# A change to a kernel

A Trainium2 kernel in raw Bass. Each change is traced through the code before it is run; then its result is given, and at the end why.

## The inputs

From the reference program:

~~~python
D_MODEL = 1024
BATCH = 1
SEQ = 512
DEPTH = 2
N_A_LAYERS = DEPTH // 2
N_B_LAYERS = DEPTH - N_A_LAYERS
D_SSM = D_MODEL
SSM_GROUP = 16
N_GROUPS = D_SSM // SSM_GROUP
STATE = 64
N_HEADS = 16
HEAD_DIM = 64
D_ATT = N_HEADS * HEAD_DIM
D_FF = 2816
CONV_W = 3
Q_BLOCK = 128
EPS = 1e-6
DT_MIN = 1e-3
DT_MAX = 1e-1
CTX_LEN = 256
GRID_W = 64
ROPE_BASE = 10000.0
GQA_HEADS = 8
GQA_KV_HEADS = 2
GQA_HEAD_DIM = 64
MLA_HEADS = 8
MLA_Q_RANK = 256
MLA_KV_RANK = 128
MLA_NOPE_DIM = 64
MLA_ROPE_DIM = 32
MLA_V_DIM = 64
ATTN_WIDTH = GQA_HEADS * GQA_HEAD_DIM + MLA_HEADS * MLA_V_DIM
ATTN_SPLITS = (GQA_HEADS * GQA_HEAD_DIM, GQA_KV_HEADS * GQA_HEAD_DIM, GQA_KV_HEADS * GQA_HEAD_DIM,
               MLA_Q_RANK, MLA_KV_RANK, MLA_ROPE_DIM, ATTN_WIDTH)
ATTN_IN = (GQA_HEADS + 2 * GQA_KV_HEADS) * GQA_HEAD_DIM + MLA_Q_RANK + MLA_KV_RANK + MLA_ROPE_DIM + ATTN_WIDTH
HY_WIDTH = D_MODEL
HY_ORDER = 2
HY_SHORT = 3
HY_BANDS = 16
HY_EMB = 1 + 2 * HY_BANDS
HY_FFN = 64
def setup_inputs(seed=0):
    out = dict(first_inputs(seed))
    for name, value in second_inputs(seed + 1).items():
        if name != "x":
            out[name + "_2"] = value
    return out
def setup_inputs(seed=0):
    import zlib
    import numpy as np
    out = dict(_drawn_inputs(seed))
    spreads = {}
    factors = {'norm_mix': 5.403,
     'norm_ffn': 2.794,
     'norm_kv': 5.363,
     'norm_final': 2.871,
     'ssm_a_re': 8.0,
     'ssm_b_re': 3.208,
     'ssm_b_im': 3.172,
     'ssm_c_re': 3.218,
     'ssm_c_im': 3.164,
     'ffn_conv_b': 8.0,
     'ctx_2': 3.129,
     'ada_b_2': 4.483,
     'norm_w_2': 4.952,
     'attn_q_norm_2': 8.0,
     'attn_k_norm_2': 8.0,
     'mla_q_norm_2': 8.0,
     'mla_kv_norm_2': 8.0,
     'hy_conv_b_2': 21.495,
     'hy_ffn_b1_2': 4.393,
     'hy_ffn_b2_2': 3.472,
     'hy_freq_2': 8.0}
    for name, (base, spread) in spreads.items():
        noise = np.random.default_rng([zlib.crc32(name.encode()), seed]).standard_normal(out[name].shape)
        drawn = base * np.exp(spread * noise) if base else spread * noise
        out[name] = __import__('jax').numpy.asarray(drawn.astype(out[name].dtype))
    for name, factor in factors.items():
        out[name] = (out[name] * factor).astype(out[name].dtype)
    return out
~~~

## The kernel

This version passes the check below. Parts that the changes do not touch are left out, as marked.

~~~python
from contextlib import ExitStack
import numpy as np
import concourse.bass as bass
from concourse import mybir
ALU = mybir.AluOpType
ACT = mybir.ActivationFunctionType
AX = mybir.AxisListType
F32 = mybir.dt.float32
F32R = mybir.dt.float32r
P = 128
D = 1024
KT = D // P
# ... lines 13 to 16 left out
FT = F // P
# ... lines 18 to 26 left out
HALF = KT * P
# ... lines 28 to 34 left out
ROUND = 12582912.0
PI_SAFE = 3.1415925
COLS = {}
_n = 0
for _name, _w in (("mix0", 8), ("mix1", 8), ("ffn0", 8), ("ffn1", 8), ("kv", 8), ("final", 8), ("nw0", 8),
                  ("nw1", 8), ("final2", 8), ("conv0", 4 * FT), ("conv1", 4 * FT), ("adab0", 24), ("adab1", 24),
                  ("qn", 1), ("kn", 1), ("mq", 2), ("mkv", 1), ("hyw", 72), ("hyb", 24), ("skip", 16),
                  ("c", 16), ("fw", 3)):
    COLS[_name] = _n
    _n += _w
NCOLS = _n
MATS = {n: i for i, n in enumerate(("ident", "ones", "negtri", "negones", "blk", "rope", "later"))}
def build(nc, A, out):
    ctx = ExitStack()
    with ctx:
        def sb(name, w):
            return ctx.enter_context(nc.sbuf_tensor(name, [P, w], F32))
        def sem(name):
            return ctx.enter_context(nc.semaphore(name))
        X = sb("X", KT * L)[:, :].rearrange("p (k t) -> p k t", k=KT)
        mats = sb("mats", len(MATS) * P)
        cols = sb("cols", NCOLS)
        sq = sb("sq", 4 * L)
        rms = sb("rms", L)
        scr = sb("scr", 4 * L)
        ada = sb("ada", 2 * 48)
        small = sb("small", 640)
        masks = ctx.enter_context(nc.sbuf_tensor("masks", [P, 2, P], mybir.dt.bfloat16))
        with nc.sbuf_tensor("Hb", [P, KT * L], F32) as Hb, nc.sbuf_tensor("ring", [P, SLOTS * PANEL], F32) as ring, \
                nc.sbuf_tensor("big", [P, BIG], F32) as big:
            pass
        with nc.sbuf_tensor("h_hi", [P, KT * L], F32R) as h_hi, nc.sbuf_tensor("raw", [P, 4 * HALF], F32) as raw, \
                nc.sbuf_tensor("h_lo", [P, KT * L], F32R) as h_lo, nc.sbuf_tensor("f_hi", [P, FT * L], F32R) as f_hi, \
                nc.sbuf_tensor("f_lo", [P, FT * L], F32R) as f_lo, nc.sbuf_tensor("w_hi", [P, 2 * HALF], F32R) as w_hi, \
                nc.sbuf_tensor("w_lo", [P, 2 * HALF], F32R) as w_lo, \
                nc.sbuf_tensor("ffn_buf", [P, BIG - 2 * FT * L - 4 * HALF], F32) as ffn_buf:
            pass
        with nc.sbuf_tensor("fore", [P, KT * L + SLOTS * PANEL + 26624], F32), \
                nc.sbuf_tensor("tail", [P, BIG - 26624], F32R) as tail:
            pass
        ctx.enter_context(nc.sbuf_tensor("rest", [P, KT * L + SLOTS * PANEL + BIG], F32))
        H = Hb[:, :].rearrange("p (k t) -> p k t", k=KT)
        psum = ctx.enter_context(nc.psum_tensor("psum", [P, 8, 512], F32))
        spec = nc.dram_tensor("spec", [2, 2, 2, P, 2048], F32, kind="Internal").ap()
        def mat(n):
            return mats[:, MATS[n] * P:(MATS[n] + 1) * P]
        def col(n, i=0, r=P):
            return cols[0:r, COLS[n] + i:COLS[n] + i + 1]
        bank_full = [sem(f"bank_full{b}") for b in range(8)]
        bank_free = [sem(f"bank_free{b}") for b in range(8)]
        slot_full = [sem(f"slot_full{s}") for s in range(SLOTS)]
        raw_full = [sem(f"raw_full{s}") for s in range(4)]
        S = {n: sem(n) for n in (
            "consts_in", "x_in0", "x_in1", "x_in2", "x_in3", "ssm_in", "sq_ready", "sq_used", "h_ready", "x_ready",
            "dve_step", "act_step", "pool_step", "ssm_par_act", "ba_ready", "pw_ready", "hid_one", "d_in", "ada_in0",
            "ada_in1", "w_hi", "w_lo", "w_read", "h_raw", "yt_hi", "h_hi", "h_lo", "gate_hi", "ada_step",
            "ada_sums", "masks_ready", "ca_ready", "bbz_ready", "x_states", "k_diag", "t_zero", "t_in", "t_in_pool",
# ... lines 92 to 98 stand in the diff
            "cols_in", "bc_in",
            "diag", "o2_part",
            "rope_in", "roped", "q_pe_in", "km_ready", "neg_max", "hid_in", "hid_ready", "dec_in", "absr", "abs_used", "abs_sum",
            "evod", "spec_out", "spec_in", "spec_read", "spec_used", "yw", "cs_ready",
            "zs_ready", "z_ready", "gate2", "out_done", "ctx_in", "dft_in", "result_out", "kpe_ready", "qkv_ready",
            "arg_ready", "w3_mixed", "first_ready", "larger")}
        freed, filled, last_release, tile = [0] * 8, [0] * 8, [None] * 8, {}
        turn = [0]
        def take(pe, key, bank=None, n=1, release=None):
            if bank is None:
                bank = turn[0] % 8
                turn[0] += 1
            for r in {last_release[b] for b in range(bank, bank + n)} - {None}:
                pe.wait_ge(*r)
            filled[bank] += 1
            if release is None:
                freed[bank] += 1
                release = (bank_free[bank], freed[bank])
            for b in range(bank, bank + n):
                last_release[b] = release
            assert key not in tile, key
            tile[key] = (bank, filled[bank], release)
            return psum[:, bank:bank + n, :] if n > 1 else psum[:, bank, :]
        def ps(key, n=1):
            b = tile[key][0]
            return psum[:, b:b + n, :] if n > 1 else psum[:, b, :]
        def full(key):
            return bank_full[tile[key][0]], tile[key][1]
        def free(key):
            return tile[key][2]
        def fills(ins, key):
            ins.then_inc(bank_full[tile[key][0]], 1)
        def frees(ins, key):
            ins.then_inc(bank_free[tile[key][0]], 1)
        slots_used, spectra_at = [SLOTS], []
        loads, occupant, loaded, ring_turn = [], [[] for _ in range(SLOTS)], [0] * SLOTS, [0]
        def panel(pe, src, kts, width=256):
            s = ring_turn[0] % slots_used[0]
            ring_turn[0] += 1
            loads.append([src, ring[:, s * PANEL:s * PANEL + kts * width], slot_full[s], occupant[s]])
            loaded[s] += 16
            pe.wait_ge(slot_full[s], loaded[s])
            return s, ring[:, s * PANEL:s * PANEL + kts * width].rearrange("p (k n) -> p k n", k=kts)
        def panel_done(s, after):
            occupant[s] = [after]
        half_width, half_read = [], []
        half_gate = {}
        half_first, raw_after = [0], [None] * 4
        def w_parts(n):
            w, q = half_width[n], n % 2
            if HALVES_AT["lat"] <= n < HALVES_AT["wo2"]:
                return f_lo[:, 8192 + HALF * q:8192 + HALF * q + w], w_hi[:, HALF * q:HALF * q + w]
            if HALVES_AT["wo2"] <= n < HALVES_AT["hy"]:
                at = (4096 + HALF * q, (6144, 0)[q])
            else:
                return [v[:, HALF * q:HALF * q + w] for v in (w_hi, w_lo)]
            return [f_hi[:, a:a + w] for a in at]
# ... lines 156 to 217 left out
        HHI, HLO = (h[:, :].rearrange("p (k t) -> p k t", k=KT) for h in (h_hi, h_lo))
        FHI = f_hi[:, :].rearrange("p (k t) -> p k t", k=FT)
        FLO_T = f_lo[:, :].rearrange("p (k t) -> p k t", k=FT)
        LATE_HI, LATE_LO = (f_lo[:, at:at + KT * L].rearrange("p (k t) -> p k t", k=KT) for at in (3072, 3072 + KT * L))
        H_PARTS = {"ffn0": (LATE_HI, LATE_LO), "kv": (LATE_HI, LATE_LO), "mix1": (HHI, HLO), "ffn1": (HHI, HLO),
                   "nw1": (HHI, HLO), "wo2": (HHI, HLO),
                   "wo3": ([f_hi[:, 4096 + k * L:4096 + (k + 1) * L] for k in range(KT)],
                           [f_hi[:, 8192 + k * L:8192 + (k + 1) * L] for k in range(6)] +
                           [f_lo[:, k * L:(k + 1) * L] for k in range(2)])}
        def flo(l, kk):
            if l or kk < 6:
                return FLO_T[:, kk, :]
            return (HHI, HLO)[(kk - 6) // KT][:, (kk - 6) % KT, :]
        ZR = scr[:, 0:2 * L].rearrange("p (k t) -> p k t", k=2)
        DOWN_R = scr[:, 2 * L:3 * L]
        R = rms[:, 0:L]
        R_COL = small[:, 584:588]
        CONVG = ffn_buf[:, 0:2 * L].rearrange("p (k t) -> p k t", k=2)
        SILU = ffn_buf[:, 2 * L:4 * L].rearrange("p (k t) -> p k t", k=2)
        ADA_UP = FT - 2
        ADA_UP1 = ADA_UP + KT
        ADA_DOWN = [range(ADA_UP + m, ADA_UP + m + 1) for m in range(KT)]
        ADA_ISSUE = [{2 * j: j for j in range(ADA_UP)} | {2 * FT + 3 * m + 2: ADA_UP + m for m in range(KT)},
                     {2 * (j - ADA_UP1): j for j in range(ADA_UP1, 48)}]
        def ada_beside_up(j):
            return j < ADA_UP or j >= ADA_UP1
        def ada_weights(j):
            v = (ffn_buf[:, 4 * L:4 * L + HALF], sq[:, 0:HALF])[j % 2] if ada_beside_up(j) else \
                ffn_buf[:, (j % 2) * HALF:(j % 2 + 1) * HALF]
            return v.rearrange("p (k n) -> p k n", k=KT)
        def ada_sums(j):
            v = sq[:, HALF:2 * HALF] if ada_beside_up(j) else ffn_buf[:, 2 * HALF:3 * HALF]
            return v.rearrange("p (s v n) -> p s v n", s=4, v=2)[:, j % 4, :, :]
        KS = f_hi[:, 0:8192].rearrange("p (h t) -> p h t", h=HEADS)
        K_REST = [v[:, k * L:(k + 1) * L] for v, n in ((f_hi[:, 8192:11264], 6), (f_lo[:, 0:2 * L], 2)) for k in range(n)]
        VT = bigv(8192, 4096).rearrange("p (s n) -> p s n", s=4)
        Q_LOW = [v[:, k * L:(k + 1) * L] for v, n in ((tail, 6), (f_lo[:, 2 * L:4 * L], 2)) for k in range(n)]
        Q_TWICE = [(LATE_HI, LATE_LO)[h % 2][:, h // 2, :] for h in range(HEADS)]
        KQ = [v[:, 3 * L:4 * L] for v in (scr, sq)]
        def half(h):
            return slice(64 * (h % 2), 64 * (h % 2) + 64)
        ZW = 1280
        ZAT = (0, 512, 1024, 896)
        LN_ = [scr[:, 0:ZW], sq[:, 0:ZW]]
        SPH, SPL = (h_lo[:, at:at + ZW] for at in (ZW, 2 * ZW))
        K_EARLY = ((0, 0), (0, 1), (0, 2), (0, 3), (1, 0), (1, 1))
        def z_of(h):
            return psum[:, 3 * (h % 2):3 * (h % 2) + 3, :]
        NEGTRI, NEGONES = (f_lo[:, at:at + P] for at in (4 * L, 4 * L + P))
        SP_PARTS = ((512, ZW), (0, 512))
        K_ALONE = [[f_lo[:, 2304 + i * P:2304 + (i + 1) * P] for i in range(4)],
                   [v[:, at + i * P:at + (i + 1) * P] for v, at in ((f_lo, 2816), (h_lo, 3840)) for i in range(2)]]
        WT = [Hb[:, 0:ZW], Hb[:, ZW:2 * ZW], Hb[:, 2 * ZW:3 * ZW], ring[:, 2 * PANEL:2 * PANEL + ZW]]
        HA = bigv(0, KT * LA).rearrange("p (k t) -> p k t", k=KT)
        XC = Hb[:, 0:KT * LC].rearrange("p (k t) -> p k t", k=KT)
        LAT_HI = [f_hi[:, 6144 + k * L:6144 + (k + 1) * L] for k in range(KT)]
        LAT_LO = [v[:, at:at + L] for v, at in [(f_hi, 10240), (f_hi, 10752)] + [(f_lo, k * L) for k in range(5)] +
                  [(f_lo, 7680)]]
        QM = bigv(0, 4096).rearrange("p (h t) -> p h t", h=8)
        KH, KL = (f_hi[:, at:at + 2 * LA].rearrange("p (h t) -> p h t", h=2) for at in (4096, 4096 + 2 * LA))
        QS = h_lo[:, :].rearrange("p (h t) -> p h t", h=8)
        Q_REST = w_hi[:, :].rearrange("p (k t) -> p k t", k=4)
        PR = [sq[:, 0:LA], sq[:, LA:2 * LA], bigv(4096 + 4 * LA, LA)]
        QA = Hb[:, 2048:4096].rearrange("p (k t) -> p k t", k=4)
        KM = bigv(7936, 8 * LA).rearrange("p (h t) -> p h t", h=8)
        G2 = bigv(14080, 4096).rearrange("p (k t) -> p k t", k=KT)
        VA = bigv(18176, 6 * P).rearrange("p (s n) -> p s n", s=6)
        VM = bigv(18944, 6 * L).rearrange("p (s n) -> p s n", s=6)
        PT = [bigv(22016 + LA * i, LA).rearrange("p (s n) -> p s n", s=6) for i in range(4)]
        DIAG = scr[:, 1024:2048].rearrange("p (b n) -> p b n", b=8)
        KA2 = bigv(25088, LA)
        CQ = bigv(25856, 2 * L).rearrange("p (k t) -> p k t", k=2)
        CKV = bigv(26880, LA)
        ROPE = bigv(27648, 4 * L).rearrange("p (a t) -> p a t", a=4)
        KPE = Hb[:, 0:LA]
        QPE = [Hb[:, 1024 + g * L:1024 + (g + 1) * L] for g in range(2)]
        Z0 = bigv(0, 4096).rearrange("p (k t) -> p k t", k=KT)
        Z1 = bigv(4096, 4096).rearrange("p (k t) -> p k t", k=KT)
        Z2 = bigv(8192, 4096).rearrange("p (k t) -> p k t", k=KT)
        ZT = sq[:, :].rearrange("p (s n) -> p s n", s=4)
        YW = bigv(12288, 4096).rearrange("p (f a n) -> p f a n", f=2, a=4)
        DFT = bigv(16384, 4096)
        FWDC = DFT[:, 0:1024].rearrange("p (s k) -> p s k", s=4)
        FWDS = DFT[:, 1024:2048].rearrange("p (s k) -> p s k", s=4)
        INVC = DFT[:, 2048:3072].rearrange("p (f t) -> p f t", f=2)
        INVS = DFT[:, 3072:4096].rearrange("p (f t) -> p f t", f=2)
        SPEC = bigv(20480, 2048)
        CS = scr[:, :].rearrange("p (a n) -> p a n", a=2)
        PD = bigv(26624, 2048)
        OCS = bigv(28672, 1024).rearrange("p (a n) -> p a n", a=2)
        SILU_G = (rms[:, 0:L], sq[:, 0:L])
        TURN_AT = {8: (0, 0), 11: (0, 1), 15: (1, 0), 19: (1, 1)}
        SPECTRUM_AT = {9: 0, 10: 1, 12: 2, 14: 3, 16: 4, 18: 5, 20: 6, 22: 7}
        BACK_AT = {13: (0, 0), 17: (0, 1), 21: (1, 0), 26: (1, 1)}
        SPEC_LOAD_AT = {t + 4: u + 1 for t, u in SPECTRUM_AT.items() if u < 7} | {9: 0}
        FE = [bigv(4096 * i, 4096).rearrange("p (d s n) -> p d s n", d=2, s=4) for i in range(2)]
        DEC = bigv(8192, 4096).rearrange("p (s n) -> p s n", s=4)
        FSUM = [sq[:, 512 * i:512 * i + 512] for i in range(2)]
        FAB = [scr[:, 1024 + 512 * i:1536 + 512 * i] for i in range(2)]
        SPO = bigv(20480, 2048)
        W3 = bigv(24576, 4096)
        FORTH = [W3[:, c:c + 512] for c in (0, 512, 2048, 2560)]
        BACKW = [W3[:, c:c + 512] for c in (1024, 1536, 3072, 3584)]
        APART = [bigv(12288 + 512 * u, 512) for u in range(4)]
        HID = (sq[:, 0:512], bigv(28672, 512))
        EMB = bigv(29184, 512)
        FIRST = [EMB[:, P * i:P * (i + 1)] for i in range(2)]
        ARG = sq[:, 512:1024]
        ODD_ABS = [bigv(14336 + 512 * i, 512) for i in range(2)]
        FILTERS = [(d, t) for t in range(4) for d in range(2)]
        INVN = small[:, 600:616]
        HID_BESIDE = (1, 4)
        def norm_src(name):
            if name == "ctx":
                return [XC[:, k, :] for k in range(KT)], LC, "ones", D
            if name[:2] == "q_":
                return [QA[:, int(name[2]), :]], L, "blk", HD
            if name == "kc":
                return [KA2[:, 0:LC]], LC, "blk", HD
            if name == "kl":
                return [KA2[:, LC:LA]], L, "blk", HD
            if name == "cq":
# ... lines 340 to 355 left out
        def _(pe):
# ... lines 357 to 558 left out
            def h_hi_wait(name):
                return lambda k: pe.wait_ge(S["h_hi"], SPLIT_AT[name] + k + 1)
# ... lines 561 to 606 left out
            for c in range(2):
                tiles = [take(pe, ("v", c, t)) for t in range(4)]
                for q in range(4):
                    hi, lo = half_panel(pe, A["kv_v"][4 * c + q][:, :], KT)
                    hi, lo = (w.rearrange("p k n -> p (k n)").rearrange("p (k n) -> p k n", k=2) for w in (hi, lo))
                    for t in range(4):
                        for k in range(2):
                            kk, tok = 2 * q + k, slice(t * P, (t + 1) * P)
# ... lines 615 to 700 left out
                if h < HEADS:
                    scores(h)
                if h >= 3:
                    values((h - 3) // 2, h % 2 == 0)
                if 1 <= h <= HEADS:
                    cumulate(h - 1)
            def o_wait(k):
                pe.wait_ge(*free(("o", k)))
            lin_split(lambda t: ("wo", t), A["attn_w_o"], 8, o_wait, o_wait, x_base=16, h=(LATE_HI, LATE_LO))
            ffn(1)
            leave_halves(full(("up1", 2 * FT - 1)))
            slots_used[0] = SLOTS
            norm("final")
            norm("nw0")
            norm("ctx")
            nh[0] += 8
            lat = lambda k: HA[:, k, LC:LA]
            lin("qa", A["in_q"], 2, lat, wait=h_wait, beside=lambda m: spread("ctx") if m == 1 else None)
            enter_halves([full(("down1", 7))])
            nh[0] += 8
            pe.wait_ge(S["h_ready"], nh[0] + 8)
            nh[0] += 8
            s, wp = panel(pe, A["in_kv"][0][:, :], KT)
            for seg, (a, b) in enumerate(((0, LC), (LC, LA))):
                key = ("ka", seg)
                o = take(pe, key)
                for k in range(KT):
                    i = pe.matmul(o[:, 0:b - a], wp[:, k, 0:P], HA[:, k, a:b], start=k == 0, stop=k == KT - 1)
                fills(i, key)
            for t2 in range(2):
                key = ("va", t2)
                o = take(pe, key)
                for t_ in range(3):
                    for k in range(KT):
                        t0 = (3 * t2 + t_) * P
                        i = pe.matmul(o[:, t_ * P:(t_ + 1) * P], HA[:, k, t0:t0 + P], wp[:, k, P:2 * P],
                                      start=k == 0, stop=k == KT - 1)
                fills(i, key)
                norm(SMALL_NORMS[t2])
            panel_done(s, full(key))
            lat_hi, lat_lo = (lambda k: pe.wait_ge(S["lat_hi"], k + 1)), (lambda k: pe.wait_ge(S["lat_lo"], k + 1))
            lin_split(lambda t: ("cq", t), A["in_cq"], 2, lat_hi, lat_lo, beside=lambda m: norm(SMALL_NORMS[2]) if m else None,
                      h=(LAT_HI, LAT_LO))
            s, wp = panel(pe, A["in_ckv"][0][:, :], KT, width=192)
            for seg, (a, b) in enumerate(((0, LC), (LC, LA))):
                for what, c0, c1, r0 in (("ckv", 0, P, 0), ("kpe", P, 192, 64)):
                    key = (what, seg)
                    o = take(pe, key)
                    for k in range(KT):
                        i = pe.matmul(o[r0:r0 + c1 - c0, 0:b - a], wp[:, k, c0:c1], HA[:, k, a:b], start=k == 0,
                                      stop=k == KT - 1)
                    fills(i, key)
                if seg == 0:
                    norm(SMALL_NORMS[3])
            panel_done(s, full(key))
            lin_split(lambda t: ("gate", t), A["in_gate"], 8, lat_hi, lat_lo,
                      beside=lambda m: norm(SMALL_NORMS[4 + m]) if m < 5 else None, h=(LAT_HI, LAT_LO))
# ... lines 758 to 764 stand in the diff
            s, wp = panel(pe, A["mla_w_uq"][0][:, :], 2, width=1024)
            def queries(key, c, bank):
                o = take(pe, key, bank=bank)
                for k in range(2):
                    i = pe.matmul(o, wp[:, k, c * P:(c + 1) * P], CQ[:, k, :], start=k == 0, stop=k == 1)
                fills(i, key)
            for t in range(4):
                queries(("qm", t), t, bank=(5, 6, 7, 0)[t])
            for g in range(2):
                queries(("qpe", g), 4 + g, bank=(5, 7)[g])
                queries(("qturn", g), 6 + g, bank=(6, 4)[g])
            panel_done(s, full(("qturn", 1)))
            s, wp = panel(pe, A["mla_w_ukv"][0][:, :], 1, width=1024)
            for t in range(4):
                for seg, (a, b) in enumerate(((0, LC), (LC, LA))):
                    key = ("km", t, seg)
                    o = take(pe, key, bank=seg + 2 * (t % 2))
                    fills(pe.matmul(o[:, 0:b - a], wp[:, 0, t * P:(t + 1) * P], CKV[:, a:b], start=True, stop=True), key)
            for t in range(6):
                key = ("vm", t)
                o = take(pe, key, bank=t % 4)
                fills(pe.matmul(o, CKV[:, t * P:(t + 1) * P], wp[:, 0, 512:1024], start=True, stop=True), key)
            panel_done(s, full(key))
            def sm_scores(n):
                h, qt = sm_head(n)
# ... lines 790 to 799 stand in the diff
                        pe.wait_ge(*free(("qm", t)))
                        for seg in range(2):
                            pe.wait_ge(*free(("km", t, seg)))
                    pe.wait_ge(S["km_ready"], 8)
                qs = slice(qt * P, (qt + 1) * P)
                for c in range(2):
                    ks = slice(c * 384, (c + 1) * 384)
                    if h < 8:
                        pe.matmul(o[:, c, 0:384], QS[:, h, qs], KH[:, h % 2, ks], start=True, stop=False)
                        i = pe.matmul(o[:, c, 0:384], QS[:, h, qs], KL[:, h % 2, ks], start=False, stop=True)
                    else:
                        i = pe.matmul(o[:, c, 0:384], QM[0:96, h - 8, qs], KM[0:96, h - 8, ks], start=True, stop=True)
                fills(i, key)
            def sm_turn(n):
                for c in range(2):
                    key = ("pt", n, c)
                    o = take(pe, key, bank=4 + c)
                    if c == 0:
                        pe.wait_ge(*free(("s", n)))
                    for t in range(3):
                        i = pe.transpose(o[:, t * P:(t + 1) * P], PR[n % 3][:, (3 * c + t) * P:(3 * c + t + 1) * P],
                                         mat("ident"))
                    fills(i, key)
            def sm_values(p_):
                t, q = p_ // 4, p_ % 2
                key = ("o2", p_ // 2)
                if q == 0:
                    take(pe, key, bank=6 + (p_ // 2) % 2)
                o = ps(key)
                if p_ == 0:
                    pe.wait_ge(*free(("va", 1)))
                    for m in range(6):
                        pe.wait_ge(*free(("vm", m)))
                for n in (2 * p_, 2 * p_ + 1):
                    for c in range(2):
                        pe.wait_ge(*free(("pt", n, c)))
                for m in range(6):
                    for a in range(2):
                        h = 2 * t + a
                        v = VA[:, m, a * 64:a * 64 + 64] if h < 8 else VM[:, m, (h - 8) * 64:(h - 7) * 64]
                        pe.matmul(o[64 * a:64 * a + 64, q * P:(q + 1) * P], v, PT[(2 * p_ + a) % 4][:, m, :],
                                  start=m == 0, stop=m == 5, skip_group_check=True)
                for a in range(2):
                    pe.wait_ge(S["diag"], 2 * p_ + a + 1)
                    i = pe.matmul(o[64 * a:64 * a + 64, (2 + q) * P:(3 + q) * P], mat("ones")[:, 0:64],
                                  DIAG[:, (2 * p_ + a) % 8, :], start=True, stop=True, skip_group_check=True)
                if q:
                    fills(i, key)
                else:
                    i.then_inc(S["o2_part"], 1)
            for n in range(64 + 4):
                if n < 64:
                    sm_scores(n)
                if n >= 5 and n % 2 == 1:
                    sm_values((n - 5) // 2)
                if 2 <= n < 66:
                    sm_turn(n - 2)
# ... lines 857 to 993 left out
        def _(act):
# ... lines 995 to 1033 left out
            def split_hi(n):
# ... lines 1035 to 1040 left out
                act.activation(w_parts(n)[0], raw[:, (n % 4) * HALF:(n % 4) * HALF + w], ACT.Copy).then_inc(S["w_hi"], 1)
            def split_rows(name, ks):
                for k in ks:
                    act.wait_ge(S["h_raw"], k + 1)
                    act.activation(HHI[:, k, :], split_buf(name, k), ACT.Copy).then_inc(S["h_hi"], 1)
            def gained(name, k):
                act.activation(H_PARTS[name][0][:, k, :], X[:, k, :], ACT.Copy, scale=col(name, k)).then_inc(S["h_hi"], 1)
# ... lines 1048 to 1302 left out
            def gated_hi(t):
                act.wait_ge(*free(("o2", 2 * t + 1)))
                if t == 0:
                    act.wait_ge(S["km_ready"], 8)
                    act.wait_ge(S["q_split"], 16)
# ... lines 1308 to 1399 left out
        def _(pool):
# ... lines 1401 to 1442 left out
            def split_lo(n):
                pool.wait_ge(S["w_hi"], n + 1)
# ... lines 1445 to 1451 left out
                    pool.wait_ge(S["lo_done"], FT)
                pool.dma_start(ada_weights(j), A[f"ada_w{j // 24}"][j % 24][:, :].rearrange("p (k n) -> p k n", k=KT)) \
                    .then_inc(S[f"ada_in{j % 2}"], 16)
            for n in range(16):
                split_lo(n)
            for n in range(HALVES):
                split_lo(HALVES_AT["ffn0"] + n)
                if n in ADA_ISSUE[0]:
                    ada_load(ADA_ISSUE[0][n])
            split_lo(HALVES_AT["k"])
            split_lo(HALVES_AT["k"] + 1)
            def other_half(sig, h, dst, src):
                pool.dma_start(dst[half(h + 1), :], src[half(h), :]).then_inc(S[sig], 16)
            for t in range(9):
                if t < 8:
                    split_lo(HALVES_AT["k"] + t + 2)
                if t:
                    pool.wait_ge(S["k_rest"], 2 * t)
                    for h in (2 * t - 2, 2 * t - 1):
                        other_half("ks_both", h, KS[:, h, :], K_REST[t - 1])
            def key_alone(h):
                if h % 2:
                    pool.dma_start(f_lo[half(h), 2816:3072], KS[half(h), h, 0:256]).then_inc(S["k_alone1"], 16)
                else:
                    pool.dma_start(f_lo[half(h), 2304:2816], KS[half(h), h, :]).then_inc(S["k_alone0"], 16)
            def key_alone_end(h):
                pool.dma_start(h_lo[half(h), 3840:4096], KS[half(h), h, 256:512]).then_inc(S["k_alone1"], 16)
            for q in range(7):
                split_lo(HALVES_AT["v"] + q + 2)
            pool.wait_ge(S["k_zeroed"], len(K_EARLY))
            for h in range(2):
                key_alone(h)
            for t in range(9):
                if t < 8:
                    split_lo(HALVES_AT["q"] + t + 1)
                if t:
                    for h in (2 * t - 2, 2 * t - 1):
                        pool.wait_ge(S["qs_hi"], h + 1)
                        other_half("qs_both" if t < 8 else "qs_last", h, Q_TWICE[h], Q_TWICE[h])
            pool.wait_ge(*full(("q", 7)))
            pool.wait_ge(S["k_zeroed"], 8)
            key_alone_end(1)
            for h in range(2, HEADS):
                pool.wait_ge(*full(("zB", h - 2)))
                key_alone(h)
                if h % 2:
                    key_alone_end(h)
            for n in range(HALVES_AT["wo"] + 1, HALVES_AT["ffn1"]):
                split_lo(n)
            for n in range(HALVES):
                split_lo(HALVES_AT["ffn1"] + n)
                if n in ADA_ISSUE[1]:
                    ada_load(ADA_ISSUE[1][n])
            pool.wait_ge(S["x_ready"], 32)
            for m in range(8):
                pool.wait_ge(*full(("down1", m)))
            pool.dma_start(XC[:, :, :], A["ctx"][:, :, :]).then_inc(S["ctx_in"], 16)
# ... lines 1509 to 1524 stand in the diff
            for h in range(8):
                pool.tensor_copy(KM[64:96, h, :], KPE[64:96, :]).then_inc(S["km_ready"], 1)
            for g in range(2):
                pool.wait_ge(S["roped"], g + 1)
                for j in range(4):
                    pool.dma_start(QM[64:96, 4 * g + j, :], QPE[g][32 * j:32 * j + 32, :]).then_inc(S["q_pe_in"], 16)
            pool.dma_start(small[0:64, 0:128], A["hy_w12"][:, :]).then_inc(S["hid_in"], 16)
            pool.dma_start(EMB[0:33, :], A["emb"][:, :]).then_inc(S["hid_in"], 16)
            pool.memset(HID[1][64:65, :], 1.0).then_inc(S["hid_one"], 1)
            pool.wait_ge(S["hid_one"], 1)
            for i in range(2):
                split_lo(HALVES_AT["wo2"] + i)
            pool.wait_ge(*full(("o2", 15)))
            pool.dma_start(W3[0:65, :], A["hy_w3"][:, :]).then_inc(S["w3_in"], 16)
            pool.dma_start(DEC[:, :, :], A["decay"][:, :, :]).then_inc(S["dec_in"], 16)
            for t in range(6):
                split_lo(HALVES_AT["wo2"] + t + 2)
            for t in range(8):
                pool.wait_ge(*full(("wo2", t)))
            pool.dma_start(DFT[:, :], A["dft"][:, :]).then_inc(S["dft_in"], 16)
            for u in range(4):
                if u == 3:
                    split_lo(HALVES_AT["hy"])
                    split_lo(HALVES_AT["hy"] + 1)
                if u >= 2:
                    pool.wait_ge(*full(("nrm", u - 2)))
                for t in range(4):
                    pool.wait_ge(S["larger"], 4 * u + t + 1)
                    if t == 0:
                        i = pool.tensor_copy(FSUM[u % 2], FAB[0])
                    else:
                        pool.wait_ge(S["abs_used"], 4 * u + t)
                        i = pool.tensor_tensor(FSUM[u % 2], FSUM[u % 2], FAB[t % 2], ALU.add)
                    i.then_inc(S["abs_used"], 1)
                pool.wait_ge(S["abs_used"], 4 * u + 4)
                pool.sem_inc(S["abs_sum"], 1)
            for n in range(HALVES_AT["hy"] + 2, HALVES_AT["end"]):
                split_lo(n)
        @block.vector
        def _(dve):
            steps = [0]
            def step(i):
                i.then_inc(S["dve_step"], 1)
                steps[0] += 1
            def own():
                dve.wait_ge(S["dve_step"], steps[0])
            TT, TS, STT = dve.tensor_tensor, dve.tensor_scalar, dve.scalar_tensor_tensor
            def inv_rms(name):
                _, n, _, _ = norm_src(name)
                dve.wait_ge(*free(("norm", name)))
                if name in WIDE_NORMS:
                    dve.reciprocal(rows_of(name), rows_of(name)).then_inc(S["rn_ready"], 1)
                    dve.wait_ge(*full(("rb", name)))
                    return ps(("rb", name))[:, 0:n]
                step(dve.reciprocal(rms[:, 0:n], rms[:, 0:n]))
                own()
                return rms[:, 0:n]
# ... lines 1582 to 1640 left out
            for w in (1, 2, 4):
                lo = slice(1, 1 + w)
                hi = slice(1 + w, 1 + 2 * w)
# ... lines 1644 to 1706 left out
            for hf in range(2):
                rr = slice(64 * hf, 64 * hf + 64)
# ... lines 1709 to 1733 left out
            def rest(name, k):
                hi, lo = H_PARTS[name]
                dve.wait_ge(S["h_hi"], SPLIT_AT[name] + k + 1)
# ... lines 1737 to 1813 left out
            def norm_split(name, gain, shift, ks, r):
                at = SPLIT_AT[name]
                def split_h(k):
                    dve.wait_ge(S["h_hi"], at + k + 1)
# ... lines 1818 to 1905 left out
                if t:
                    k_rest(t - 1)
            k_rest(7)
            dve.wait_ge(S["ks_both"], 256)
            for c in range(2):
                for t in range(4):
                    key = ("v", c, t)
                    dve.wait_ge(*full(key))
                    frees(TS(VT[:, t, c * 512:c * 512 + 512], ps(key), R_COL[:, t:t + 1], None, ALU.mult), key)
            for h, i in K_EARLY:
                dve.memset(K_ALONE[h][i][half(h + 1), :].bitcast(F32), 0.0).then_inc(S["k_zeroed"], 1)
            for t in range(8):
                dve.wait_ge(*full(("q", t)))
                if t == 7:
                    for i in (2, 3):
                        dve.memset(K_ALONE[1][i][half(0), :].bitcast(F32), 0.0).then_inc(S["k_zeroed"], 1)
                dve.wait_ge(*((S["q_low"], t - 1) if t >= 2 else (S["k_rest"], 16)))
                frees(STT(KQ[t % 2], ps(("q", t)), HD ** -0.5, R, ALU.mult, ALU.mult), ("q", t))
                if t:
                    q_low(t - 1)
            q_low(7)
            dve.tensor_copy(NEGTRI, mat("negtri")).then_inc(S["neg_ready"], 1)
            dve.tensor_copy(NEGONES, mat("negones")).then_inc(S["neg_ready"], 1)
            for h in range(HEADS + 3):
                if h < HEADS:
                    for q, (lo, hi) in enumerate(SP_PARTS):
                        n = 2 * h + q + 1
                        dve.wait_ge(S["ln_ready"], n)
                        z, sp = z_of(h).rearrange("p b n -> p (b n)")[:, lo:hi], LN_[h % 2][:, lo:hi]
                        STT(sp, z, 0.0, sp, ALU.max, ALU.add).then_inc(S["sp_raw"], 1)
                        dve.wait_ge(S["sp_raw"], n)
                        if h:
                            dve.wait_ge(S["cum_done"], 3 * (h - 1) + 2 + q)
                        dve.tensor_copy(SPH[:, lo:hi], sp).then_inc(S["sp_hi"], 1)
                        dve.wait_ge(S["sp_hi"], n)
                        TT(SPL[:, lo:hi], sp, SPH[:, lo:hi].bitcast(F32), ALU.subtract).then_inc(S["sp_lo"], 1)
                if h >= 4 and h % 2 == 0:
                    t = (h - 4) // 2
                    dve.wait_ge(*full(("o", t)))
                    step(dve.tensor_copy(LATE_HI[:, t, :], ps(("o", t))))
                    own()
                    frees(TT(LATE_LO[:, t, :], ps(("o", t)), LATE_HI[:, t, :].bitcast(F32), ALU.subtract), ("o", t))
            add_x("wo", then="ffn1")
            ffn(1)
            norm("final", lambda k: col("final", k), lambda k: X[:, k, :])
            dve.wait_ge(S["h_ready"], 16)
            norm("nw0", lambda k: adac(0, 1, k), lambda k: HA[:, k, LC:LA], shift=lambda k: adac(0, 0, k))
            norm("ctx", lambda k: adac(0, 1, k, 1), lambda k: HA[:, k, 0:LC], shift=lambda k: adac(0, 0, k, 1))
            for k in range(KT):
                dve.wait_ge(S["lat_hi"], k + 1)
                TT(LAT_LO[k], HA[:, k, LC:LA], LAT_HI[k].bitcast(F32), ALU.subtract).then_inc(S["lat_lo"], 1)
            outs = {"kc": [KA2[:, 0:LC]], "kl": [KA2[:, LC:LA]], "cq": [CQ[:, 0, :], CQ[:, 1, :]], "cc": [CKV[:, 0:LC]],
                    "cl": [CKV[:, LC:LA]]}
            gains = {"q": "qn", "kc": "kn", "kl": "kn", "cq": "mq", "cc": "mkv", "cl": "mkv"}
            for name in SMALL_NORMS:
                o = [QA[:, int(name[2]), :]] if name[0:2] == "q_" else outs[name]
                gname = "qn" if name[0:2] == "q_" else gains[name]
# ... lines 1963 to 1969 stand in the diff
                dve.wait_ge(*full(key))
                frees(TT(rt, ps(key), ROPE[:, 1, :], ALU.mult), key)
                step(TT(q, q, ROPE[:, 0, :], ALU.mult))
                own()
                dve.wait_ge(*free(key))
                step(TT(q, q, rt, ALU.add))
                own()
                for a in range(2):
                    rr = slice(64 * a, 64 * a + 64)
                    v, hi, lo, sig = (QA[rr, t, :], QS[rr, 2 * t + a, :], Q_REST[rr, t, :], "q_split") if t < 4 else \
                        (KA2[rr, :], KH[rr, a, :], KL[rr, a, :], "k_split")
                    dve.tensor_copy(hi, v).then_inc(S[sig], 1)
                    dve.wait_ge(S[sig], 2 * a + 1 + (4 * t if t < 4 else 0))
                    TT(lo, v, hi.bitcast(F32), ALU.subtract).then_inc(S[sig], 1)
            def rope_queries(g):
                turned = scr[:, g * L:(g + 1) * L]
                dve.wait_ge(*full(("qpe", g)))
                dve.wait_ge(*full(("qturn", g)))
                frees(TT(QPE[g], ps(("qpe", g)), ROPE[:, 2, :], ALU.mult), ("qpe", g))
                frees(TT(turned, ps(("qturn", g)), ROPE[:, 3, :], ALU.mult), ("qturn", g))
                dve.wait_ge(*free(("qpe", g)))
                dve.wait_ge(*free(("qturn", g)))
                TT(QPE[g], QPE[g], turned, ALU.add).then_inc(S["roped"], 1)
            def rope_key():
                k_, turned = KPE[64:96, LC:LA], scr[64:96, 0:L]
                dve.wait_ge(*free(("kpe", 1)))
                step(TT(turned, KPE[96:128, LC:LA], ROPE[96:128, 3, :], ALU.mult))
                step(TT(k_, k_, ROPE[64:96, 2, :], ALU.mult))
                own()
                TT(k_, k_, turned, ALU.add).then_inc(S["kpe_ready"], 1)
            def sm_max(n):
                dve.wait_ge(*full(("s", n)))
                mx = small[:, 588 + n % 4:589 + n % 4]
                step(dve.tensor_reduce(mx, ps(("s", n), 2)[:, :, 0:384], AX.XY, ALU.max))
                own()
                if n >= 4:
                    dve.wait_ge(*free(("s", n - 4)))
                TS(small[:, 576 + n % 4:577 + n % 4], mx, -sm_scale(n), None, ALU.mult).then_inc(S["neg_max"], 1)
            def sm_inv(n):
                dve.wait_ge(*free(("s", n)))
                inv = small[:, 616 + n % 8:617 + n % 8]
                step(dve.reciprocal(inv, small[:, 580 + n % 4:581 + n % 4]))
                own()
                if n >= 8:
                    dve.wait_ge(*values_read(n - 8))
                TS(DIAG[:, n % 8, :], mat("ident"), inv, None, ALU.mult).then_inc(S["diag"], 1)
            def sm_evac(n):
                key = ("pt", n, 1)
                if n >= 4:
                    dve.wait_ge(*values_read(n - 4))
                dve.wait_ge(*full(key))
                frees(dve.tensor_copy(PT[n % 4][:, 3:6, :], ps(key)[:, 0:384].rearrange("p (s n) -> p s n", s=3)), key)
            def sm_gate(hp):
                t, key = hp // 2, ("o2", hp)
                g, o = G2[:, t, (hp % 2) * FB:(hp % 2 + 1) * FB], ps(key)
                dve.wait_ge(*full(key))
                if hp % 2 == 0:
# ... lines 2027 to 2369 left out
~~~

## The check

Each version is built for the chip and then run in the instruction-level simulator with its race detector on. The run must end, and the outputs must be finite and agree with the reference within bounds. A version can fail by a data race, a semaphore race, a deadlock, NaN or inf, wrong values, a read of memory that it has not written, or a refusal by the build. The simulator fills memory that was never written with NaN and refuses most reads of bytes that still belong to an earlier tile.

## Change 1, to the kernel above

~~~diff
--- before.py
+++ after.py
@@ -92,7 +92,7 @@
             "conv_base", "silu_ready", "ln_ready", "sp_raw", "cum_done", "s_lat",
             "rn_ready",
             "ks_hi", "ks_both", "qs_hi", "qs_both", "qs_last",
-            "q_split", "k_split", "q_both", "k_both",
+            "q_split", "k_split", "q_both0", "q_both1", "q_both2", "q_both3", "k_both",
             "w3_in", "conv_done", "lo_done", "k_rest", "q_low",
             "v_read",
             "neg_ready", "lat_hi", "lat_lo", "g_hi", "g_lo", "z_hi", "z_lo", "sp_hi", "sp_lo", "k_zeroed", "k_alone0", "k_alone1",
@@ -758,7 +758,7 @@
             leave_halves(full(("gate", 7)))
             slots_used[0] = 2
             pe.wait_ge(S["qkv_ready"], len(SMALL_NORMS) + 1)
-            for t in range(5):
+            for t in (4, 0, 1, 2, 3):
                 key = ("rot", t)
                 o = take(pe, key, bank=t)
                 fills(pe.matmul(o, mat("rope"), QA[:, t, :] if t < 4 else KA2[:, LC:LA], start=True, stop=True), key)
@@ -790,10 +790,11 @@
                 key = ("s", n)
                 o = take(pe, key, bank=2 * (n % 2), n=2)
                 if n == 0:
-                    pe.wait_ge(S["q_split"], 16)
-                    pe.wait_ge(S["q_both"], 128)
                     pe.wait_ge(S["k_split"], 4)
                     pe.wait_ge(S["k_both"], 64)
+                if n % 8 == 0 and n < 32:
+                    pe.wait_ge(S["q_split"], n // 2 + 4)
+                    pe.wait_ge(S[f"q_both{n // 8}"], 32)
                 if n == 32:
                     pe.wait_ge(S["q_pe_in"], 128)
                     for t in range(4):
@@ -1509,16 +1510,16 @@
             pool.dma_start(ROPE[:, :, :], A["rope"][:, :, :]).then_inc(S["rope_in"], 16)
             for n in range(HALVES_AT["lat"], HALVES_AT["wo2"]):
                 split_lo(n)
-            for t in range(4):
-                for a in range(2):
-                    own_, other = slice(64 * a, 64 * a + 64), slice(64 - 64 * a, 128 - 64 * a)
-                    pool.wait_ge(S["q_split"], 4 * t + 2 * a + 2)
-                    pool.dma_start(QS[other, 2 * t + a, :], Q_REST[own_, t, :]).then_inc(S["q_both"], 16)
             for a in range(2):
                 own_, other = slice(64 * a, 64 * a + 64), slice(64 - 64 * a, 128 - 64 * a)
                 for part, ready in ((KH, 2 * a + 1), (KL, 2 * a + 2)):
                     pool.wait_ge(S["k_split"], ready)
                     pool.dma_start(part[other, a, :], part[own_, a, :]).then_inc(S["k_both"], 16)
+            for t in range(4):
+                for a in range(2):
+                    own_, other = slice(64 * a, 64 * a + 64), slice(64 - 64 * a, 128 - 64 * a)
+                    pool.wait_ge(S["q_split"], 4 * t + 2 * a + 2)
+                    pool.dma_start(QS[other, 2 * t + a, :], Q_REST[own_, t, :]).then_inc(S[f"q_both{t}"], 16)
             pool.wait_ge(S["kpe_ready"], 1)
             pool.wait_ge(*free(("kpe", 0)))
             pool.wait_ge(*free(("kpe", 1)))
@@ -1963,7 +1964,7 @@
                 norm(name, lambda k: col(gname, k), lambda k: o[k], sig="qkv_ready")
             dve.wait_ge(S["qkv_ready"], len(SMALL_NORMS) + 1)
             dve.wait_ge(S["rope_in"], 16)
-            for t in range(5):
+            for t in (4, 0, 1, 2, 3):
                 key = ("rot", t)
                 q = QA[:, t, :] if t < 4 else KA2[:, LC:LA]
                 rt = scr[:, (t % 2) * L:(t % 2 + 1) * L]
~~~

### Trace

1. The diff, hunk by hunk.
 - Names: `q_both` becomes `q_both0` to `q_both3`.
 - PE rotation loop: order 0..4 becomes 4,0,1,2,3; banks stay `bank=t`, sources QA and KA2.
 - `sm_scores`: at n=0 only `k_split` 4 and `k_both` 64 remain of the old list. At n=0,8,16,24 there are waits on `q_split` n//2+4 and on `q_both{n//8}` 32.
 - Pool: the KH/KL copies move ahead of the QS copies, and each QS copy increments `q_both{t}`.
 - DVE rotation loop: the same order 4,0,1,2,3, with scratch `scr[:, (t % 2) * L:...]`.

2. Names and counts. The printed dictionary grows from 107 to 110 names. With 16 bank semaphores, 4 `raw_full` and a few slots this stays below the 256 of the Trainium skill's overview, of which some are reserved. Each `q_both{t}` gets two DMAs of 16, so 32 means that both are complete. `k_both` gets four, so 64 is complete. Neither wait can be met by a partial sum.

3. PE rotation. `take(pe, ("rot", 4), bank=4)` now precedes bank 0. PE and DVE both start at t=4, so `full(("rot", 4))` is met first. Could a bank release come from a later DVE step? DVE handled all five rotations in one loop before as well, and each needed its bank, so a release after that loop would have blocked the old order too. No cycle follows from the printed lines.

4. DVE scratch. t=4 and t=0 both use `scr[:, 0:L]`, one after the other, where the old order alternated. Does t=0 overwrite `rt` while t=4 still reads it? The reader is `step(TT(q, q, rt, ALU.add))`, followed by `own()`, which waits for every DVE step. The write for t=0 comes after that. Closed by `own()`.

5. Split counts. For t=4, `k_split` waits are 1 and 3, with increments to 4. For t=0 the `q_split` waits are 1 and 3; for t=2 they are 9 and 11; for t=3 they are 13 and 15, ending at 16. The q tiles still run in ascending order, so Pool's `4 * t + 2 * a + 2` (2, 4, ..., 16) names the right tile.

6. Does early writing of KH/KL hit live operands? KL is f_hi 5632 to 7168 and overlaps `LAT_HI[0]` and `LAT_HI[1]` (6144 to 7168), which the gate matmuls read. DVE writes it after `full(("rot", 4))`, whose matmul PE issues after the gates; by the Trainium skill's TensorE page, matmuls complete in program order. Closed.

7. Which heads does n cover? `sm_values` uses t = p_//4 and n = 2*p_ + a with h = 2*t + a, so n=0..7 are heads 0 and 1, n=8..15 are heads 2 and 3, and n=24..31 are heads 6 and 7. The waits at n=0 (`q_split` 4, `q_both0`), n=8 (8, `q_both1`) and n=24 (16, `q_both3`) cover the QS operands that `sm_scores` reads. The reads of QS are sound.

8. The removed block also held `q_both` 128 before the first score. What else hung on it? The source of those DMAs is `Q_REST[own_, t, :]`, a view of `w_hi`. The question is who overwrites `w_hi` after the first score.

9. Where `w_hi` lies. The overlay orders h_hi (4096), raw (4*HALF = 4096), h_lo (4096), f_hi (22*512 = 11264), f_lo (11264), w_hi (2048), w_lo (2048), ffn_buf, against Hb (4096), ring, big. `SLOTS` and `PANEL` are defined in omitted lines. A panel of `KT` by 256 is 2048, and four slots give 8192, the size of raw plus h_lo. Two printed facts agree. `WT[3]` at `ring[:, 2 * PANEL:...]` of width 1280 ends where `SPH` begins in h_lo at ZW = 1280. Also 2*FT*L + 4*HALF = 26624, the start of `tail` in big. So f_hi is big 0 and w_hi is big 22528 to 24576.

10. `Q_REST[:, t, :]` in big: t=0 is 22528 to 23040, t=1 is 23040 to 23552, t=2 is 23552 to 24064, t=3 is 24064 to 24576.

11. `PT = [bigv(22016 + LA * i, LA) ...]` with LA = 768 (CTX_LEN 256 + 512): PT[0] is 22016 to 22784, PT[1] is 22784 to 23552, PT[2] is 23552 to 24320, PT[3] is 24320 to 25088. These cover all of `Q_REST`. PT[1]'s second half, 23168 to 23552, lies inside t=1; PT[2] lies in t=2 and t=3; PT[3] reaches the end of t=3.

12. Who writes PT first? `sm_evac(1)` on DVE writes `PT[1][:, 3:6, :]` after `dve.wait_ge(*full(("pt", 1, 1)))`; the `values_read` wait applies only for n >= 4. PE's transposes for n=1 follow `free(("s", 1))`, whose chain goes back to `sm_scores(1)`. Before that, PE has waited for `q_split` 4, `k_split` 4, `k_both` 64 and `q_both0` 32. Nothing there says that the t=1 copies have read `Q_REST[:, 1, :]`.

13. Does another link order them? The t=1 DMAs increment only `q_both1`, awaited at n=8; `sm_turn(1)` is issued on PE at n=3. `sm_evac(2)` and `sm_evac(3)` likewise write over t=2 and t=3 sources, whose waits stand at n=16 and n=24. `km_ready` is awaited by PE at n=32, and a Pool copy issued after a DMA shows issue, not completion; the DMA page of the Trainium skill makes the completion semaphore the ordering. ACT's evacuation of the first half of PT is in omitted lines, but the DVE half needs none of them. In the old code PE's `q_both` 128 before score 0 covered all eight reads.

14. The rest. `gated_hi` waits for `q_split` 16 and `km_ready` 8, which still count the same. HLO rows alias QS heads, and row t is written after heads 2t and 2t+1 are consumed, past the matching waits.

15. Weighing. Counts, operands and legality hold. The fault is a missing order between the t=1..3 DMA reads of `Q_REST` and the DVE writes of PT[1..3]. It exists on every schedule, since no semaphore links the two. Lucky timing might still give right values, but the race detector should report it before the outputs are compared. The forecast is a data race.

Verdict before the run: it fails with a data race (chance of passing: 5 in 100).

### Result

The version failed with a data race.

~~~text
RaceCondition: Single-core race (core 0)
WRITE(big) without proper synchronization with prior op READ(w_hi) that updates q_both1 to 16, but this WRITE only waited on q_both1 >= 0. The prior op is SDMA packets on SWDGE queue 0 (qPoolDynamic) engines 0,1,2,3,4,5,6,7,8,9,10,11,12,13,14,15 (#122 on engine 0).
Prior Instruction I-15034 :  PL DMACopy wait:S[q_split]>=6 out=[dt.float32r@h_lo_set+263168:[[4096, 64], [1, 512]]] in=[dt.float32r@w_hi_set+512:[[2048, 64], [1, 512]]] queue=qPoolDynamic mode=Copy oob_is_err=True cce_op=AluOpType.bypass single_packet=False ant_dge_precooked=False  update:S[q_both1]+=16
Current Instruction I-13325 : ACT Activation wait:S[bank_full4]>=49 out=[dt.float32@big_set+22784:[[29760, 128], [1, 384]]] in=[dt.float32@psum_set+2048:[[4096, 128], [1, 384]], 0, 1, 0] func=ActivationFunctionType.Copy  update:S[bank_free4]++1
~~~

## Trying a fix

Steps 12 and 13 found it. I-15034 is the `q_both1` copy of `Q_REST[0:64, 1, :]` (`w_hi` +512); I-13325 writes `PT[1]`'s first half at `big` +22784, after `bank_full4`. `sm_turn(1)` needs `q_both1`; `sm_turn(2)` needs `q_both2` and `q_both3`, which also cover `PT[3]`.

~~~diff
--- before.py
+++ after.py
@@ -813,4 +813,6 @@
                 fills(i, key)
             def sm_turn(n):
+                for t in {1: (1,), 2: (2, 3)}.get(n, ()):
+                    pe.wait_ge(S[f"q_both{t}"], 32)
                 for c in range(2):
                     key = ("pt", n, c)
~~~

The transposes whose `bank_full` releases both evacuations now follow the complete copies, so the ACT and DVE writes of `PT[1]`, `PT[2]` and `PT[3]` are ordered. Scores 0 to 3 are still issued before the first new wait. The copies need only `q_split`, which DVE finishes before the softmax, so no cycle appears. No semaphore or count changes. What remains is a second fault in a left-out line that relied on `q_both` 128. Chance of passing: 86 in 100.

The patched version passed the check.

The run confirms the order from the `q_both` copies through the transposes to both evacuations (not run on a chip). This cures the fault.

"The copies need only `q_split`" is false: Pool first passes the `k_split` waits, which DVE also meets before the softmax.

Only scores 0 to 4 can still precede the last copies, and the `q_both1` to `q_both3` waits in `sm_scores` become redundant. Waits in both evacuations would also serve.

## Why change 1 failed

The rule is that of the Trainium skill's DMA page: only the full completion count shows that a transfer is done. In the passing kernel `pe.wait_ge(S["q_both"], 128)` before score 0 covered all eight copies, their reads of the source included. A chip could be harmed too: ACT could replace low parts of the queries before the copy reads them (not run).

The trace in hindsight. Steps 8 to 13 decided it. The run names ACT's half of `PT[1]`, whose code is left out; the trace followed DVE's half, the same fault by its sister write.

Step 13 is false in "`sm_evac(2)` and `sm_evac(3)` likewise write over t=2 and t=3 sources": on DVE `sm_evac(3)` writes big 24704–25088, past the end of `Q_REST` at 24576, and `sm_evac(2)` does not run there, only on ACT. Step 15's "DVE writes of PT[1..3]" fails likewise for `PT[2]`, which ACT alone writes, and for `PT[3]`, of which only the first half, 24320–24704, reaches t=3. Step 12's first writer of `PT` is not strictly `sm_evac(1)`: `sm_evac(0)` on ACT writes `PT[0]` before it, but `PT[0]`, 22016–22784, reaches only t=0 of `Q_REST`, which `q_both0` covers.

Step 9 inferred `SLOTS` and `PANEL` from printed aliases, and the overlap in the message bears out the placement. Step 14 leans partly on left-out lines; the patched version's pass showed no fault there.

To carry over. When one wait for several DMA copies is split so that later copies are awaited later, check who reuses their source buffer in between, through every alias of it, besides who reads their destination.
